# A change to a kernel

A Trainium2 kernel in Tile. Each change is traced through the code before it is run; then its result is given, and at the end why.

## The inputs

From the reference program:

~~~python
D_MODEL = 1024
BATCH = 1
SEQ = 512
DEPTH = 1
GRID_W = 64
CTX_LEN = 256
N_MIX_GROUPS = 4
D_GROUP = D_MODEL // N_MIX_GROUPS
D_MIX = N_MIX_GROUPS * D_GROUP
A_HEADS = 4
A_QK = 32
A_V = D_GROUP // A_HEADS
Q_BLOCK = 128
ROPE_BASE = 10000.0
B_HEADS = 4
B_DIM = D_GROUP // B_HEADS
WIN_R = 8
WIN_C = 16
POOL_SIZES = (2, 4, 8, 16)
POOL_CH = D_GROUP // len(POOL_SIZES)
HY_CH = D_GROUP
HY_ORDER = 2
HY_SHORT = 3
HY_BANDS = 16
HY_EMB = 1 + 2 * HY_BANDS
HY_HIDDEN = 64
HY_SIN_FREQ = 1.0
HY_MIN_DECAY = math.log(1e-2) / 1.5
HY_MAX_DECAY = math.log(1e-2) / 0.3
D_IN = 2 * A_HEADS * 2 * A_QK + A_HEADS * A_V + 3 * B_HEADS * B_DIM + D_GROUP + (HY_ORDER + 1) * HY_CH
N_EXPERTS = 16
N_EXPERT_GROUPS = 4
TOPK_GROUPS = 1
TOP_K = 2
D_EXPERT = 512
EPS = 1e-6
kernel_name = 'hybrid_diffusion_parallel_heads_moe'
F32 = jnp.float32
_drawn_inputs = setup_inputs
def setup_inputs(seed: int = 0) -> dict:
    key = jax.random.key(seed)
    ks = iter(jax.random.split(key, 40))
    def nrm(shape, s):
        return s * jax.random.normal(next(ks), shape, F32)
    return {
        'x': nrm((BATCH, SEQ, D_MODEL), 1.0),
        'c': nrm((BATCH, D_MODEL), 1.0),
        'ctx': nrm((BATCH, CTX_LEN, D_MODEL), 1.0),
        'c_ctx': nrm((D_MODEL,), 1.0),
        'norm1_g': 1.0 + nrm((DEPTH, D_MODEL), 0.1),
        'norm2_g': 1.0 + nrm((DEPTH, D_MODEL), 0.1),
        'ada_w': nrm((DEPTH, D_MODEL, 6 * D_MODEL), 0.5 * D_MODEL ** -0.5),
        'ada_b': nrm((DEPTH, 6 * D_MODEL), 0.02),
        'w_in': nrm((DEPTH, D_MODEL, D_IN), D_MODEL ** -0.5),
        'w_out': nrm((DEPTH, D_MIX, D_MODEL), D_MIX ** -0.5),
        'a_lambda': nrm((DEPTH, 4, A_QK), 0.1),
        'a_subln_g': 1.0 + nrm((DEPTH, A_V), 0.1),
        'b_rpb': nrm((DEPTH, B_HEADS, 2 * WIN_R - 1, 2 * WIN_C - 1), 0.1),
        'pool_w': nrm((DEPTH, len(POOL_SIZES), POOL_CH, POOL_CH), POOL_CH ** -0.5),
        'pool_scale': 1.0 + nrm((DEPTH, D_GROUP), 0.1),
        'hy_short_w': nrm((DEPTH, HY_SHORT, (HY_ORDER + 1) * HY_CH), 0.5),
        'hy_short_b': nrm((DEPTH, (HY_ORDER + 1) * HY_CH), 0.02),
        'hy_f_w1': nrm((DEPTH, HY_EMB, HY_HIDDEN), HY_EMB ** -0.5),
        'hy_f_b1': nrm((DEPTH, HY_HIDDEN), 0.1),
        'hy_f_w2': nrm((DEPTH, HY_HIDDEN, HY_HIDDEN), HY_HIDDEN ** -0.5),
        'hy_f_b2': nrm((DEPTH, HY_HIDDEN), 0.1),
        'hy_f_w3': nrm((DEPTH, HY_HIDDEN, HY_ORDER * 2 * HY_CH), HY_HIDDEN ** -0.5),
        'hy_f_b3': nrm((DEPTH, HY_ORDER * 2 * HY_CH), 0.1),
        'hy_skip': nrm((DEPTH, HY_ORDER, HY_CH), 0.5),
        'router_w': nrm((D_MODEL, N_EXPERTS), D_MODEL ** -0.5),
        'router_b': nrm((N_EXPERTS,), 0.01),
        'moe_w1': nrm((DEPTH, N_EXPERTS, D_MODEL, D_EXPERT), D_MODEL ** -0.5),
        'moe_w3': nrm((DEPTH, N_EXPERTS, D_MODEL, D_EXPERT), D_MODEL ** -0.5),
        'moe_w2': nrm((DEPTH, N_EXPERTS, D_EXPERT, D_MODEL), D_EXPERT ** -0.5),
        'final_g': 1.0 + nrm((D_MODEL,), 0.1),
    }
def setup_inputs(seed=0):
    import zlib
    import numpy as np
    out = dict(_drawn_inputs(seed))
    spreads = {}
    factors = {'a_lambda': 8.0, 'b_rpb': 32.416, 'a_subln_g': 3.203, 'pool_scale': 3.227}
    for name, (base, spread) in spreads.items():
        noise = np.random.default_rng([zlib.crc32(name.encode()), seed]).standard_normal(out[name].shape)
        drawn = base * np.exp(spread * noise) if base else spread * noise
        out[name] = jnp.asarray(drawn.astype(out[name].dtype))
    for name, factor in factors.items():
        out[name] = (out[name] * factor).astype(out[name].dtype)
    return out
~~~

## The kernel

This version passes the check below. Parts that the changes do not touch are left out, as marked.

~~~python
import math
from contextlib import ExitStack
import concourse.bass as bass
import concourse.tile as tile
from concourse import mybir
from concourse._compat import with_exitstack
F32 = mybir.dt.float32
F32R = mybir.dt.float32r
I32 = mybir.dt.int32
AF = mybir.ActivationFunctionType
ALU = mybir.AluOpType
AX = mybir.AxisListType
PSUM = bass.MemoryType.PSUM
# ... lines 14 to 20 left out
NS = NE + ND
NX = 8
# ... lines 23 to 32 left out
C_TOK = 768
C_BEF = 772
C_VAL = 788
C_KEY = 796
NC_A = 812
OOB = 1024.0
HALF = 0.49609375
W_WIN = (0, 8, 24, 32)
@with_exitstack
def tile_hybrid_block(ctx, tc, ins, out):
    nc = tc.nc
    V, A, G, T, SY = nc.vector, nc.scalar, nc.gpsimd, nc.tensor, nc.sync
    def open_pool(name, side=None, space=None):
        st = ExitStack()
        kw = {"space": space} if space is not None else {"reuse_waits": "tile"}
        if side is not None:
            kw["side"] = side
        return st.enter_context(tc.tile_pool(name=name, bufs=1, **kw)), st
    def classes(pool, *sizes):
        def get(shape, dt, name, bufs=None):
            n = 4 * math.prod(shape[1:])
            for size, cnt in sizes:
                if n <= size:
                    return pool.tile(shape, dt, tag=f"c{size}", name=name, bufs=cnt)
            raise ValueError(name)
        return get
    def f(ap):
        return ap.bitcast(F32)
    def split(hi, lo, src, eng=None):
        A.copy(hi, src)
        (eng or V).tensor_sub(lo, src, f(hi))
    def mm3(ps, a, b, start, stop):
        T.matmul(ps, a[0], b[0], start=start, stop=False)
        T.matmul(ps, a[0], b[1], start=False, stop=False)
        T.matmul(ps, a[1], b[0], start=False, stop=stop)
    cst, _s = open_pool("cst", "left")
    ctx.enter_context(_s)
    rawp, _s = open_pool("rawp", "left")
    ctx.enter_context(_s)
    wsp, _s = open_pool("wsp", "left")
    ctx.enter_context(_s)
    dr = ctx.enter_context(tc.tile_pool(name="dr", bufs=1, space=DRAM))
    NRAW, NWH = 2, 2
    class Weights:
# ... lines 77 to 83 left out
                t = pool.tile([128, 2048], F32, tag=tag, name="raw", bufs=2)
                self.ld[i] = SY.dma_start(t, self.srcs[i][0])
                self.raw[i] = t
        def split(self, upto):
            for i in range(len(self.hi), min(upto, len(self.srcs))):
                self.load(i + 1)
                if not self.srcs[i][1]:
                    self.hi[i] = None
                    continue
                hi = wsp.tile([128, 2048], F32R, tag="wh", name="wh", bufs=NWH)
                lo = wsp.tile([128, 2048], F32R, tag="wl", name="wl", bufs=NWH)
                if len(self.srcs[i]) > 2:
                    self.srcs[i][2](self.raw[i])
                split(hi, lo, self.raw[i], self.srcs[i][1])
                self.hi[i] = [hi, lo]
# ... lines 99 to 101 left out
        def get(self, i):
            self.load(i + 1 + self.ahead)
            self.split(i + 1)
            if self.hi[i] is None:
                return self.raw[i]
            return self.hi[i]
    def behind(ins, first, sync=True):
        kind = mybir.DependencyClass.Sync if sync else mybir.DependencyClass.NoSync
        tc.add_manual_dep(ins.ins, first.ins.name, mybir.DependencyInfo(kind, mybir.DependencyReason.DATA),
                          reason="load order")
    def run(g):
        for _ in g:
# ... lines 114 to 136 left out
    tokid = ca[:, C_TOK:C_TOK + 4]
# ... lines 138 to 150 left out
    epsb = cst.tile([128, 1], F32, name="epsb")
# ... lines 152 to 161 left out
    rowd = dr.tile([4, 1024], F32, name="rowd")
    xld = dr.tile([512, 1024], F32, name="xld")
# ... lines 164 to 166 left out
    def xbank(name, shape=(128, 512)):
        return psx.tile(list(shape), F32, tag="x", name=name, bufs=2)
    def jbank(name, shape=(128, 512)):
        return psx.tile(list(shape), F32, tag="j", name=name, bufs=2)
    def tbank(name, shape=(128, 512)):
        return pst.tile(list(shape), F32, tag="t", name=name, bufs=4)
# ... lines 173 to 176 left out
        return htp.tile(shape, F32R, tag=f"h{i}", name=name, bufs=1)
# ... lines 178 to 180 left out
        A.activation(dst, ssq, AF.Sqrt, scale=1.0 / n, bias=epsb)
        V.reciprocal(dst, dst)
    def load_x(src, nt, first=None):
# ... lines 184 to 219 left out
        V.tensor_scalar(u, p, bias, None, op0=ALU.add)
        V.tensor_scalar(k, u, TWO_PI_INV, MAGIC, op0=ALU.mult, op1=ALU.add)
        V.tensor_scalar(k, k, MAGIC, None, op0=ALU.subtract)
# ... lines 223 to 229 left out
        T.matmul(p, w1s, zt, start=True, stop=True)
# ... lines 231 to 300 left out
    def ada1():
        for c in range(8):
# ... lines 303 to 308 left out
            wv = [t_.rearrange("p (k n) -> p k n", k=8) for t_ in w]
# ... lines 310 to 322 left out
    def modulate(xs, vi):
        nt = len(xs)
        n = nt * 128
        for k in range(8):
# ... lines 327 to 330 left out
            if vi == 0:
                hi, lo = hT[0][k // 4][:, k % 4, :], hT[1][k // 4][:, k % 4, :]
            else:
                hi, lo = hC[0][:, k, :], hC[1][:, k, :]
# ... lines 335 to 376 left out
    srcs, at = [(ins["w_in"][GS[0]], G)], {GS[0]: 0}
    for g, nx in zip(GS, GS[1:] + (None,)):
# ... lines 379 to 387 left out
        at[i, c] = len(srcs)
# ... lines 389 to 419 left out
    def proj_T(g, with_ctx, use, get=None):
# ... lines 421 to 477 left out
        A.activation(u, hb, AF.Identity, scale=shw[:, 6 + ct:7 + ct], bias=shb[:, ct:ct + 1])
# ... lines 479 to 592 left out
    def use_aqk(dst, rope, scale=1.0):
# ... lines 594 to 640 left out
    def attnA():
        avs = aw([128, 6, 256], F32, "av")
        SY.dma_start(avs, avd.rearrange("(j p) c -> p j c", p=128))
        tiles = [(h, qt) for h in range(4) for qt in range(4)]
        qk, ss, st = {}, {}, {}
        def load(h):
            qs = aw([96, 2, 512], F32R, "qst")
            ks = aw([96, 2, 768], F32R, "kst")
            for cmp in range(2):
                r0 = h * 64 + cmp * 32
# ... lines 651 to 667 left out
        def soft(ti, h, qt):
# ... lines 669 to 672 left out
            for cmp in range(2):
                s = ss.pop((h, qt, cmp))
                V.tensor_reduce(ml[:, cmp:cmp + 1], s[:, 0:768], axis=AX.X, op=ALU.min)
                A.activation(e[:, cmp, :], s[:, 0:768], AF.Exp, scale=-1.0, bias=ml[:, cmp:cmp + 1],
                             accum_out=ml[:, 2 + cmp:3 + cmp])
# ... lines 678 to 688 left out
        def outp(h, qt):
# ... lines 690 to 709 left out
            if qt == 3 and h % 2 == 1:
                os_ = st["os"]
# ... lines 712 to 746 left out
        A.activation(q, pl, AF.Copy, scale=-0.125)
# ... lines 748 to 755 left out
    def use_pool(m, pl, pc):
# ... lines 757 to 776 left out
        def fin():
# ... lines 778 to 780 left out
            A.activation(o.rearrange("p (c r) -> p r c", r=8), p.rearrange("p (r c) -> p r c", r=8), AF.Copy,
                         scale=psc[:, m:m + 1])
# ... lines 783 to 791 left out
        for i, _ in enumerate(proj_N(5, put_v(bvd, pw), pw)):
# ... lines 793 to 801 left out
    def attnB():
# ... lines 803 to 820 left out
        tiles = [(h, qt) for h in range(4) for qt in range(4)]
        ld, sB, st = {}, {}, {}
        def load(hp):
# ... lines 824 to 830 left out
            cs_ = slice(hp * 128, hp * 128 + 128)
# ... lines 832 to 834 left out
        def load_bias(h):
            bias = b1[h] if h < 2 else bw([128, 4, 256], F32, "bias", 2)
            SY.dma_start(bias, ins["bias"][h])
            ld["b", h] = bias
        def scores(h, qt):
            bq, bk, _, _ = ld[h // 2]
# ... lines 841 to 851 left out
        for ti, (h, qt) in enumerate(tiles):
# ... lines 853 to 858 left out
            _, _, bv, bvx = ld[h // 2]
            bias = ld["b", h]
# ... lines 861 to 928 left out
    def wo_unit(w, half, j, kh, ks):
# ... lines 930 to 934 left out
        xv = xl[j][:, half * 512:(half + 1) * 512]
# ... lines 936 to 947 left out
        for half in range(2):
# ... lines 949 to 952 left out
        for half in range(2):
# ... lines 954 to 958 left out
    for _ in range(3):
        next(wo_)
    for i, _ in enumerate(fillB):
# ... lines 962 to 983 left out
    T.matmul(p, ones, rsum, start=True, stop=True)
# ... lines 985 to 988 left out
    V.scalar_tensor_tensor(sc2b, sc2b, 1.0, n2b, op0=ALU.add, op1=ALU.mult)
# ... lines 990 to 1003 left out
    def rnorm(j):
        xv = xl[j]
        s1 = we([128, 1024], F32, "xsq")
        r = rs2[:, j:j + 1]
        A.activation(s1, xv, AF.Square, accum_out=r)
# ... lines 1009 to 1016 left out
        for n in range(2):
            cs_ = slice(n * 512, n * 512 + 512)
# ... lines 1019 to 1024 left out
    for n, (j, half) in enumerate(units):
# ... lines 1026 to 1032 left out
    exw = rt_.tile([128, 1], F32, name="exw")
# ... lines 1034 to 1040 left out
    def mp(shape, dt, name):
        tag, n = MB[name]
        return mo_.tile(shape, dt, tag=tag, name=name, bufs=n)
    def small(shape, name, dt=F32):
        return rs_.tile(shape, dt, name=name)
    fl = lambda t: t.rearrange("p a b -> p (a b)")
    jg = lambda t: t.rearrange("p j (g a) -> p (j g) a", a=4)
    b4 = lambda t: t[:, None, :].to_broadcast([128, 4, 16])
    mx = small([128, 4, 1], "r_mx")
    V.tensor_reduce(mx, lg, axis=AX.X, op=ALU.max)
    sco = small([128, 4, 16], "r_sc")
    V.tensor_tensor(sco, lg, mx.to_broadcast([128, 4, 16]), op=ALU.subtract)
    last_act = A.activation(sco, sco, AF.Exp)
    behind(put_h[3](), last_act, False)
    wp_s.close()
    V.tensor_reduce(mx, sco, axis=AX.X, op=ALU.add)
    V.reciprocal(mx, mx)
    V.tensor_tensor(sco, sco, mx.to_broadcast([128, 4, 16]), op=ALU.mult)
    sel = small([128, 4, 16], "r_sel")
    V.tensor_tensor(sel, sco, b4(rbias), op=ALU.add)
# ... lines 1061 to 1066 left out
    V.tensor_reduce(fl(gs), pr, axis=AX.X, op=ALU.max)
    def ranks(dst, src, n, nm):
        t = small([128, n, 4, 2, 4], "rk" + nm)
        o = src[:, :, None, :].to_broadcast([128, n, 4, 4])
        m = src[:, :, :, None].to_broadcast([128, n, 4, 4])
        V.tensor_tensor(t[:, :, :, 0, :], o, m, op=ALU.is_equal)
        V.tensor_tensor(t[:, :, :, 1, :], o, m, op=ALU.is_gt)
        V.tensor_tensor(t[:, :, :, 0, :], t[:, :, :, 0, :], bef[:, None].to_broadcast([128, n, 4, 4]), op=ALU.mult)
        V.tensor_reduce(dst, t.rearrange("p n m a b -> p (n m) (a b)"), axis=AX.X, op=ALU.add)
# ... lines 1076 to 1080 left out
    V.tensor_scalar(gm, grk.rearrange("p j (g o) -> p (j g) o", o=1), 0.5, None, op0=ALU.is_lt)
    oh = small([128, 2, 4, 16], "r_oh")
    for k in range(2):
        V.scalar_tensor_tensor(jg(oh[:, k]), jg(erk), float(k), gm.to_broadcast([128, 16, 4]), op0=ALU.is_equal,
                               op1=ALU.mult)
# ... lines 1086 to 1088 left out
    T.matmul(pc_, ones, fl(M), start=True, stop=True)
    pp_ = xbank("ppos", (128, 64))
    T.matmul(pp_, ltri, fl(M), start=True, stop=True)
    tot = pc_.rearrange("p (j e) -> p j e", j=4)
    cnt = small([128, 16], "r_cnt")
    V.tensor_reduce(cnt, tot.rearrange("p j e -> p e j"), axis=AX.X, op=ALU.add)
    key = small([128, 16], "r_key")
    V.scalar_tensor_tensor(key, cnt, 16.0, ekey, op0=ALU.mult, op1=ALU.add)
    cmp_ = small([128, 16, 16], "r_cmp")
    V.tensor_tensor(cmp_, key[:, None, :].to_broadcast([128, 16, 16]),
                    key[:, :, None].to_broadcast([128, 16, 16]), op=ALU.is_gt)
    rk = small([128, 16], "r_rk")
    V.tensor_reduce(rk, cmp_, axis=AX.X, op=ALU.add)
# ... lines 1102 to 1105 left out
    V.tensor_scalar(un, rk, ND_LO - 0.5, -2.0, op0=ALU.is_gt, op1=ALU.mult)
    V.scalar_tensor_tensor(un, rk, NE - NSM - 0.5, un, op0=ALU.is_gt, op1=ALU.add)
    tb = small([128, 16], "r_tb")
    V.scalar_tensor_tensor(tb, rk, -HALF, wn, op0=ALU.add, op1=ALU.add)
# ... lines 1110 to 1118 left out
    def place(get, base, op):
        s_ = get([128, 4, 16], F32, "p_s")
        v_ = get([128, 4, 16], F32, "p_v")
        V.scalar_tensor_tensor(s_, pos, 1.0 / 128.0, b4(base), op0=ALU.mult, op1=ALU.add)
        V.scalar_tensor_tensor(v_, pos, -1.0 / 64.0, b4(un), op0=ALU.mult, op1=op)
        V.tensor_mul(s_, s_, v_)
        t_ = get([128, 2, 4, 16], F32, "p_t")
        V.tensor_tensor(t_, oh, s_[:, None].to_broadcast([128, 2, 4, 16]), op=ALU.mult)
        sk = get([128, 8], F32, "p_sk")
        V.tensor_reduce(sk.rearrange("p (k j) -> p k j", k=2), t_, axis=AX.X, op=ALU.add)
        q_ = get([128, 8], F32, "p_q")
        V.tensor_scalar(q_, sk, MAGIC, None, op0=ALU.add)
        V.tensor_scalar(q_, q_, MAGIC, None, op0=ALU.subtract)
        r_ = get([128, 8], F32, "p_r")
        V.tensor_sub(r_, sk, q_)
        V.tensor_scalar(r_, r_, 128.0, 128.0 * HALF, op0=ALU.mult, op1=ALU.add)
        return q_, r_
    def spread(ohp, q_, r_, msk, k4, nt):
        o = V.tensor_tensor(ohp[:, k4], iota[:, None, :].to_broadcast([128, 4, 128]),
                        r_[:, k4, None].to_broadcast([128, 4, 128]), op=ALU.is_equal)
        V.tensor_tensor(msk[:, k4], iota[:, None, 0:nt].to_broadcast([128, 4, nt]),
                        q_[:, k4, None].to_broadcast([128, 4, nt]), op=ALU.is_equal)
        return o
    def lookup(p, ohp, oht, msk, val, k4, after=None, vafter=None):
        nt, nv = msk.shape[2], val.shape[2]
        o = V.tensor_tensor(oht[:, k4], msk[:, k4, None, :].to_broadcast([128, 4, nv, nt]),
                        val[:, k4, :, None].to_broadcast([128, 4, nv, nt]), op=ALU.mult)
        if vafter is not None:
            behind(o, vafter, False)
        for i in range(k4.start, k4.stop):
            m = T.matmul(fl(p), ohp[:, i, :], oht[:, i].rearrange("p a b -> p (a b)"), start=(i == 0), stop=(i == 7))
            if after is not None:
                behind(m, after, False)
        return m
    vid = ca[:, C_VAL:C_VAL + 8].rearrange("p (a b) -> p a b", b=1)
    rget = lambda shape, dt, name: small(shape, name, dt)
    q_, r_ = place(rget, tb, ALU.is_gt)
    ohp = mp([128, 8, 128], F32R, "ohp")
# ... lines 1157 to 1159 left out
    halves = (slice(0, 4), slice(4, 8))
    for k4 in halves:
        crit = spread(ohp, q_, r_, msk, k4, NS)
        pid_end = lookup(pid, ohp, oht[0], msk, vid, k4)
    ids = small([128, 1, NS], "r_ids", I32)
    V.tensor_scalar(ids, pid, OOB, None, op0=ALU.add)
    NXG = 2
    order = [0, 1, 8, 9, 2, 10, 3, 11, 4, 12, 5, 13, 6, 14, 7, 15]
    tiles = []
    for s in order:
        for q in range(2 if ND_LO <= s < ND_LO + ND else 1):
            col = s + q + (s > ND_LO) + (s > ND_LO + 1)
            tiles.append((s, q, s >= NE - NSM or (s == ND_LO + 1 and q == 1), col))
    rows_of = lambda k: 64 if tiles[k][2] else 128
# ... lines 1174 to 1176 left out
    tab = {"ids": ids}
    def gather(xg, tix, rows=128):
        return G.indirect_dma_start(out=xg[0:rows], out_offset=None, in_=hld[:, :],
                                    in_offset=bass.IndirectOffsetOnAxis(ap=tab["ids"][0:rows, 0, tix:tix + 1], axis=0),
                                    bounds_check=511, oob_is_err=False)
    for i in range(NXG):
        gin = gather(xgs[i], tiles[i][3], rows_of(i))
    gate = small([128, 2, 4], "r_gate")
    tt = small([128, 2, 4, 16], "r_tt")
    behind(V.tensor_tensor(tt, oh, sco[:, None].to_broadcast([128, 2, 4, 16]), op=ALU.mult), crit, False)
    V.tensor_reduce(gate, tt, axis=AX.X, op=ALU.add)
# ... lines 1188 to 1190 left out
    V.tensor_tensor(gate, gate, gsum[:, None, :].to_broadcast([128, 2, 4]), op=ALU.mult)
    vg = small([128, 8, 2], "r_vg")
# ... lines 1193 to 1195 left out
    V.tensor_copy(vg[:, :, 0], f(ghi))
    V.tensor_sub(vg[:, :, 1], gatef, f(ghi))
    pgt = jbank("pgt", (128, 2, NS))
    for k4 in halves:
        lookup(pgt, ohp, oht[1], msk, vg, k4, pid_end, crit)
    gsl = small([128, NS], "r_gsl")
    A.copy(gsl, pgt[:, 0, :])
    gsl_op = V.tensor_add(gsl, gsl, pgt[:, 1, :])
    tab["gsl"] = gsl
    behind(V.tensor_tensor(cmp_, rk[:, None, :].to_broadcast([128, 16, 16]),
                           iota[:, 0:16, None].to_broadcast([128, 16, 16]), op=ALU.is_equal), crit, False)
    V.tensor_tensor(cmp_, cmp_, iota[:, None, 0:16].to_broadcast([128, 16, 16]), op=ALU.mult)
    eos = small([128, 16], "r_eos")
    V.tensor_reduce(eos, cmp_, axis=AX.X, op=ALU.add)
    eosi = small([128, 16], "r_eosi", I32)
    behind(G.tensor_copy(eosi, eos), gin, False)
    cap = small([128, 16], "r_cap")
    behind(V.tensor_scalar(cap, un, -64.0, None, op0=ALU.mult), crit, False)
    cd = small([128, 16], "r_cd")
    V.tensor_sub(cd, cnt, cap)
    nx = small([128, 16], "r_nx")
    V.tensor_scalar(nx, cd, 0.5, None, op0=ALU.is_gt)
    for th in (128.5, 256.5):
        V.scalar_tensor_tensor(nx, cd, th, nx, op0=ALU.is_gt, op1=ALU.add)
    xi = small([128, 16], "r_xi")
    zz = small([128, 16], "r_zz")
    V.memset(zz, 0.0)
    V.tensor_tensor_scan(xi, nx, zz, 0.0, op0=ALU.add, op1=ALU.add)
    nxi = small([128, 1], "r_nxi", I32)
    V.tensor_copy(nxi, xi[:, 15:16])
    psx_s.close()
    psm, psm_s = open_pool("psm", None, PSUM)
    rc_, rc_s = open_pool("rc", "left")
    ring = ([(r2_, "r2", NR2)] * (NR2 - 2) + [(rb_, "rb", NRB)] * NRB + [(rx_, "rx", NRX)] * NRX +
            [(rawp, "raw", NRAW)] * NRAW + [(r2_, "r2", NR2)] * 2)
    rot = [0]
    def ring_tile(name):
        pool, tag, n = ring[rot[0] % len(ring)]
        rot[0] += 1
        return pool.tile([128, 2048], F32, tag=tag, name=name, bufs=n)
    mw = ins["moe_w"]
    mwr = mw.rearrange("e c p n -> (e c p) n")
    g2b = rb_.tile([128, 1024], F32, tag="gb", name="g2b", bufs=1)
    SY.dma_start(g2b, rowd[3].partition_broadcast(128))
    def x_prep(xg, get, small=False):
        if small:
            xT = get([128, 8, 2, 64], F32R, "xTs")
        else:
            xT = [get([128, 8, 128], F32R, f"xT{q}") for q in range(2)]
        r = 64 if small else 128
        for g in range(2):
            p = psm.tile([128, 4, r], F32, tag="tp", name="tpx", bufs=2)
            for i in range(4):
                k = g * 4 + i
                T.transpose(p[:, i, :], xg[0:r, k * 128:(k + 1) * 128], ident[0:r, 0:r])
            k4 = slice(g * 4, g * 4 + 4)
            if small:
                split(xT[:, k4, 0, :], xT[:, k4, 1, :], p)
            else:
                split(xT[0][:, k4, :], xT[1][:, k4, :], p)
        if small:
            return xT.rearrange("p k a b -> p k (a b)")
        return xT
    def mm(st, ps, x, k, w, start, stop):
        if st["small"]:
            T.matmul(ps, x[:, k, :], w[0], start=start, stop=False)
            T.matmul(ps, x[:, k, :], w[1], start=False, stop=stop)
        else:
            mm3(ps, [t[:, k, :] for t in x], w, start, stop)
    def up(st, c, w):
        if c == 0:
            tag, n = st.get("pt", ("h", 2))
            st["ph"] = psm.tile([128, 2, 512], F32, tag=tag, name="h", bufs=n)
        wv = [t_.rearrange("p (k n) -> p k n", k=4) for t_ in w]
        for i in range(4):
            k = (c // 2) * 4 + i
            mm(st, st["ph"][:, c % 2, :], st["xT"], k, [v[:, i, :] for v in wv], k == 0, k == 7)
    def act(st, tix, get):
        ph = st["ph"]
        r = 128
        if st["small"]:
            r = 64
            sb = get([64, 2, 512], F32, "hsum")
            A.copy(sb, ph[64:128])
            V.tensor_add(sb, ph[0:64], sb)
            ph = sb
        hs = get([r, 512], F32, "hs")
        A.activation(hs, ph[:, 0], AF.Silu)
        V.scalar_tensor_tensor(hs, hs, tab["gsl"][0:r, tix:tix + 1], ph[:, 1], op0=ALU.mult, op1=ALU.mult)
        st["hs"] = hs
    def act_t(st, get):
        r = 64 if st["small"] else 128
        p = psm.tile([128, 4, r], F32, tag="tp", name="tph", bufs=2)
        for i in range(4):
            T.transpose(p[:, i, :], st["hs"][:, i * 128:(i + 1) * 128], ident[0:r, 0:r])
        if st["small"]:
            hx = get([128, 4, 2, 64], F32R, "hxs")
            split(hx[:, :, 0, :], hx[:, :, 1, :], p)
            st["hx"] = hx.rearrange("p k a b -> p k (a b)")
# ... lines 1295 to 1303 stand in the diff
            for n in range(2):
                mm(st, st["py"][:, n, :], st["hx"], fk, [v[:, i, n * 512:(n + 1) * 512] for v in wv], fk == 0, fk == 3)
    def finish(st, tix, get, parts=1):
        r = 64 if st["small"] else 128
        ysb = get([r, 1024], F32, "ysb")
        py = st["py"]
        pf = py.rearrange("p a b -> p (a b)")
        w = 1024 // parts
        for n in range(parts):
            cs_ = slice(n * w, n * w + w)
            if st["small"]:
                A.copy(ysb[:, cs_], pf[64:128, cs_])
                V.tensor_add(ysb[:, cs_], pf[0:64, cs_], ysb[:, cs_])
                V.tensor_mul(ysb[:, cs_], ysb[:, cs_], g2b[0:64, cs_])
            else:
                V.tensor_mul(ysb[:, cs_], pf[:, cs_], g2b[:, cs_])
        G.indirect_dma_start(out=xld[:, :],
                             out_offset=bass.IndirectOffsetOnAxis(ap=tab["ids"][0:r, 0, tix:tix + 1], axis=0),
# ... lines 1322 to 1332 stand in the diff
    ups = lambda s: [(t, c + d) for c in (0, 2) for t in of(s) for d in range(2)]
    downs = lambda s: [(t, c) for t in of(s) for c in (4, 5)]
    steps = ups(order[0])
    for n, s in enumerate(order):
        if n + 1 < NE:
            steps += ups(order[n + 1])
        steps += downs(s)
    first = [steps.index((t, 0)) for t in range(len(tiles))]
    chunks = []
    last_use = {}
    for i, (t, c) in enumerate(steps):
        k = (tiles[t][0], c)
        if k not in chunks:
            chunks.append(k)
        last_use[k] = i
    eids = {}
    wq = {}
    flight = []
    def paced(ins):
        if len(flight) >= 3:
            tc.add_manual_dep(ins.ins, flight[-3].ins.name,
# ... lines 1354 to 1362 stand in the diff
        else:
# ... lines 1364 to 1391 stand in the diff
                            last_sub[:] = [o]
                        if n < NW and eng is V:
                            behind(o, gsl_op, False)
            wq[k] = w
            n += 1
    sts = [{"small": t[2]} for t in tiles]
    prepped = [0]
    def prep_next():
        k = prepped[0]
        if k < len(tiles):
            sts[k]["xT"] = x_prep(xgs[k % NXG], mp, tiles[k][2])
            if k + NXG < len(tiles):
                gather(xgs[k % NXG], tiles[k + NXG][3], rows_of(k + NXG))
            prepped[0] += 1
    NDN = 2
    dup = mo_.tile([128, 2, 64], F32, name="dup")
    V.tensor_copy(dup, ident[:, None, 0:64].to_broadcast([128, 2, 64]))
    idf = small([128, NDN], "d_id")
    dense, ohd = [], []
    def dense_ids():
        for i in range(NDN):
            st, tix = sts[len(tiles) - NDN + i], tiles[len(tiles) - NDN + i][3]
            if st["small"]:
                t_ = small([128, 1], "d_t")
                V.tensor_copy(t_, ids[:, 0, tix:tix + 1])
                p = psm.tile([128, 1], F32, tag="tp", name="dup", bufs=2)
                T.matmul(p, fl2(dup), t_, start=True, stop=True)
                V.tensor_copy(idf[:, i:i + 1], p)
            else:
                V.tensor_copy(idf[:, i:i + 1], ids[:, 0, tix:tix + 1])
            ohd.append(mo_.tile([128, 512], F32R, name=f"ohd{i}"))
            for j in range(4):
# ... lines 1424 to 1451 stand in the diff
            prep_next()
        if c < 4:
            up(st, c, wq[k])
# ... lines 1455 to 1568 stand in the diff
    rx_s.close()
    r2_s.close()
    psm_s.close()
def _consts():
    import numpy as np
    f32 = np.float32
    c = {}
    pos = np.arange(S)
    t_of = (pos % 8) * 64 + pos // 8
    ca = np.zeros((128, NC_A), f32)
    i = np.arange(128)
    ca[:, C_ID:C_ID + 128] = np.eye(128)
    for m in range(128):
        if m % 32 < 16:
            ca[m + 16, C_ROT + m] = -1.0
        else:
            ca[m - 16, C_ROT + m] = 1.0
    ca[:, C_BONE:C_BONE + 128] = (i[:, None] // 64 == i[None, :] // 64) / 64.0
    ca[:, C_ONES:C_ONES + 128] = 1.0
    ca[:, C_LT:C_LT + 128] = i[:, None] < i[None, :]
    ca[:, C_IOTA:C_IOTA + 128] = i[None, :]
    ca[:, C_TOK:C_TOK + 4] = i[:, None] + 128 * np.arange(4)[None, :]
    ca[:, C_BEF:C_BEF + 16] = (np.arange(4)[None, :] < np.arange(4)[:, None]).reshape(16)
    key = 15.0 - np.arange(16)
    key[0:2] = (2e6, 1e6)
    ca[:, C_KEY:C_KEY + 16] = key
    va = np.zeros((128, 2, 4), f32)
    va[:] = (i[:, None] + 128 * np.arange(4)[None, :] - OOB)[:, None, :]
    ca[:, C_VAL:C_VAL + 8] = va.reshape(128, 8)
    c["ca"] = ca
    inv = f32(10000.0) ** (-np.arange(8, dtype=f32) / f32(8))
    row = (t_of // 64).astype(f32)
    col = (t_of % 64).astype(f32)
    ang = np.concatenate([row[:, None] * inv, col[:, None] * inv], axis=-1).astype(f32)
    cs = np.stack([np.cos(ang), np.sin(ang)], 0).astype(f32)
    c["rope"] = np.ascontiguousarray(cs[:, :, i % 16].transpose(2, 0, 1))
    t = np.arange(S, dtype=f32)
    par = np.concatenate([np.arange(0, S, 2), np.arange(1, S, 2)])
    tn = (t / f32(S - 1)).astype(f32)
    bands = np.linspace(1e-4, 15, 16, dtype=f32)
    ang = (f32(2.0 * math.pi / S) * t[:, None] * bands[None, :]).astype(f32)
    z = np.concatenate([tn[:, None], np.cos(ang), np.sin(ang)], axis=-1).astype(f32)
    c["zt"] = np.ascontiguousarray(z[par].T)
    lo, hi = math.log(1e-2) / 1.5, math.log(1e-2) / 0.3
    deltas = np.abs(np.linspace(lo, hi, 256, dtype=f32))
    dec = np.exp(-tn[:, None] * deltas).astype(f32)
    c["dec"] = np.ascontiguousarray(dec[par].reshape(4, 128, 256).transpose(1, 0, 2))
    s = np.arange(256, dtype=np.float64)
# ... lines 1617 to 1619 left out
    mats = [np.cos(we), np.cos(wo), np.sin(we), np.sin(wo), np.cos(we).T, np.sin(we).T]
# ... lines 1621 to 1630 left out
    for w in (2, 4, 8, 16):
        cnt.append(np.clip(ti + w // 2, 0, S) - np.clip(ti - w // 2, 0, S))
    ic = (f32(1.0) / np.stack(cnt, 0).astype(f32)).astype(f32)
    c["icnt"] = np.ascontiguousarray(ic.repeat(64, axis=0).reshape(2, 128, S).transpose(1, 0, 2))
    return c
def _layout(inp):
# ... lines 1637 to 1645 left out
    colf = lambda a: a.reshape(-1, 128).T
# ... lines 1647 to 1674 left out
    d["fg"] = g["final_g"]
    rpb = np.pad(g["b_rpb"][0], ((0, 0), (0, 1), (0, 1)), constant_values=-BIG)
    bias = np.zeros((4, 128, 4, 256), f32)
    q = np.arange(128)
    kk = np.arange(256)
    for qt in range(4):
# ... lines 1681 to 1688 left out
        bias[:, :, qt, :] = rpb[:, i0, i1]
    d["bias"] = bias
# ... lines 1691 to 1696 left out
def kernel(**inputs):
# ... lines 1698 to 1705 left out
    for name, a in data.items():
        arrays[f"in_{name}_dram"] = a
        aps[name] = nc.dram_tensor(f"in_{name}_dram", a.shape, _mybir.dt.from_np(a.dtype), kind="ExternalInput").ap()
# ... lines 1709 to 1714 left out
~~~

## The check

Each version is built for the chip and then run in the instruction-level simulator with its race detector on. The run must end, and the outputs must be finite and agree with the reference within bounds. A version can fail by a data race, a semaphore race, a deadlock, NaN or inf, wrong values, a read of memory that it has not written, or a refusal by the build. The simulator fills memory that was never written with NaN and refuses most reads of bytes that still belong to an earlier tile. Tile gives a tile its slot at its first write; tiles of one tag take their slots in the order in which the code first writes them, while other ready work may be reordered; a deadlock over slots is found when the kernel is built.

## Change 1, to the kernel above

~~~diff
--- before.py
+++ after.py
@@ -1295,9 +1295,15 @@
         else:
             st["hx"] = [get([128, 4, 128], F32R, f"hx{q}") for q in range(2)]
             split(st["hx"][0], st["hx"][1], p)
-    def down(st, c, w):
+    def down(st, c, w, k_=None):
         if c == 4:
             st["py"] = psm.tile([128, 2, 512], F32, tag="y", name="y", bufs=1)
+        if k_ in byc:
+            wv = [k4v(t_) for t_ in w]
+            for cs_ in cuts(k_):
+                for i in range(4):
+                    mm(st, st["py"][:, c - 4, cs_], st["hx"], i, [v[:, i, cs_] for v in wv], i == 0, i == 3)
+            return
         wv = [t_.rearrange("p (k n) -> p k n", k=2) for t_ in w]
         for i in range(2):
             fk = (c - 4) * 2 + i
@@ -1322,11 +1328,11 @@
                              in_=ysb, in_offset=None, bounds_check=511, oob_is_err=False, compute_op=ALU.add)
     NW = 4
     AHEAD = 3
-    LAST, NLAST = 2, 1
+    LAST, WL = 2, 10
     NPO = 1
     WC = 1280
     def w_moe(i):
-        i %= NW
+        i = (i + 2) % NW
         pool, x, n = (wsp, "", NWH) if i < NWH else (rc_, "2", NW - NWH)
         return [pool.tile([128, 2048], F32R, tag=q + x, name=q, bufs=n) for q in ("wh", "wl")]
     of = lambda s: [t for t, x in enumerate(tiles) if x[0] == s]
@@ -1354,9 +1360,11 @@
                               mybir.DependencyInfo(mybir.DependencyClass.Sync, mybir.DependencyReason.DATA),
                               reason="loads in flight")
         flight.append(ins)
-    def pieces(k):
-        n = LAST if chunks.index(k) >= len(chunks) - NLAST else 1
-        return [slice(i * 2048 // n, (i + 1) * 2048 // n) for i in range(n)]
+    byc = chunks[-2:]
+    def cuts(k):
+        n = LAST if k == chunks[-1] else 1
+        return [slice(i * 512 // n, (i + 1) * 512 // n) for i in range(n)]
+    k4v = lambda t: t.rearrange("p (k n) -> p k n", k=4)
     def load_w(t, s, c):
         if s < 2:
             src = mw[s, c]
@@ -1364,28 +1372,46 @@
             if s not in eids:
                 eids[s] = SY.value_load(eosi[0:1, s:s + 1], min_val=0, max_val=NE - 1)
             src = mw[bass.ds(eids[s], 1), c].rearrange("e p n -> p (e n)")
-        for cs_ in pieces((s, c)):
-            paced(SY.dma_start(t[:, cs_], src[:, cs_]))
+        if (s, c) not in byc:
+            paced(SY.dma_start(t, src))
+            return
+        src = mw[bass.ds(eids[s], 1), 4:6].rearrange("e c p (k n) -> p (e c) k n", k=2)
+        for cs_ in cuts((s, c)):
+            o = (c - 4) * 512
+            for i in range(2):
+                ld = SY.dma_start(k4v(t)[:, 2 * i:2 * i + 2, cs_], src[:, i, :, o + cs_.start:o + cs_.stop])
+            paced(ld)
     loads = [k for k in chunks if k[0] < 2] + [k for k in chunks if k[0] > 1]
     raws = {}
     last_sub = []
+    def load_next():
+        kl = loads[len(raws)]
+        raws[kl] = ring_tile("mw")
+        load_w(raws[kl], *kl)
     def ensure(m):
         n = len(wq)
         while n <= m:
             k = chunks[n]
             while k not in raws:
-                kl = loads[len(raws)]
-                raws[kl] = ring_tile("mw")
-                load_w(raws[kl], *kl)
+                load_next()
             t, w = raws[k], w_moe(n)
-            for ps in pieces(k):
-                ci = A.copy(w[0][:, ps], t[:, ps])
+            cs = cuts(k)
+            for ps in cs:
+                if len(cs) == 1:
+                    v = [t] + w
+                    wc = (0, 0, 2048, 0)[n] if n < NW else WC
+                    end = 2048
+                else:
+                    v = [k4v(x)[:, :, ps] for x in [t] + w]
+                    end = ps.stop - ps.start
+                    wc = WL * end // 16
+                ci = A.copy(v[1], v[0])
                 if n < 4:
                     behind(ci, last_act, False)
-                wc = ps.start + ((0, 0, 2048, 0)[n] if n < NW else WC * (ps.stop - ps.start) // 2048)
-                for eng, cs_ in ((V, slice(ps.start, wc)), (G, slice(wc, ps.stop))):
-                    if cs_.start < cs_.stop:
-                        o = eng.tensor_sub(w[1][:, cs_], t[:, cs_], f(w[0][:, cs_]))
+                for eng, e in ((V, slice(0, wc)), (G, slice(wc, end))):
+                    if e.start < e.stop:
+                        q = [x[..., e] for x in v]
+                        o = eng.tensor_sub(q[2], q[0], f(q[1]))
                         if n == 3:
                             behind(o, gin, False)
                         if eng is V:
@@ -1424,28 +1450,111 @@
                 V.tensor_scalar(ohd[i][:, j * 128:(j + 1) * 128], iota, float(128 * j), idf[:, i:i + 1], op0=ALU.add,
                                 op1=ALU.is_equal)
     fl2 = lambda t: t.rearrange("p a b -> p (a b)")
-    def dense_y(st, get):
-        i = len(dense)
-        oh_ = ohd[i]
-        pf = fl2(st["py"])
-        y = get([128, 1024], F32, "ysb")
-        hi, lo = get([128, 1024], F32R, "yhi"), get([128, 1024], F32R, "ylo")
-        for n in range(2):
-            cs_ = slice(n * 512, n * 512 + 512)
-            o = V.tensor_mul(y[:, cs_], pf[:, cs_], g2b[:, cs_])
-            if i == 0:
-                behind(o, last_sub[0], False)
-            split(hi[:, cs_], lo[:, cs_], y[:, cs_])
-        dense.append((oh_, hi, lo))
+    def dense_y(st, get, n, cs):
+        if n == 0:
+            st["yd"] = [get([128, 1024], *x) for x in ((F32, "ysb"), (F32R, "yhi"), (F32R, "ylo"))]
+        for c in cs:
+            cs_ = slice(n * 512 + c.start, n * 512 + c.stop)
+            y, hi, lo = [t[:, cs_] for t in st["yd"]]
+            V.tensor_mul(y, st["py"][:, n, c], g2b[:, cs_])
+            split(hi, lo, y)
+    fin = []
+    half = lambda t, i: t[:, (i % 2) * 1024:(i % 2) * 1024 + 1024]
+    H = [slice(0, 512), slice(512, 1024)]
+    def reload(xvs):
+        for j in range(4):
+            SY.dma_start(xvs[j], xld[j * 128:(j + 1) * 128, :])
+    def delta(p, j, i, n, c):
+        for q in range(2):
+            T.matmul(p[:, c], ohd[i][:, j * 128:(j + 1) * 128], dst[i]["yd"][1 + q][:, n * 512 + c.start:n * 512 + c.stop],
+                     start=(i == 0 and q == 0), stop=(i == NDN - 1 and q == 1))
+    def gather_half(j, p, n):
+        V.tensor_add(xvs[j][:, H[n]], p, xvs[j][:, H[n]])
+        A.activation(os_[j][:, H[1]], xvs[j][:, H[n]], AF.Square, accum_out=r0[j][:, n:n + 1])
+        if n == 0:
+            G.tensor_mul(os_[j][:, H[0]], xvs[j][:, H[0]], fg[:, H[0]])
+    def overflow():
+        big2 = [ring_tile("fin") for _ in range(5)]
+        xvs = [half(big2[j // 2], j) for j in range(4)]
+        os_ = [half(big2[2 + j // 2], j) for j in range(4)]
+        fg = half(big2[4], 0)
+        r0 = [cst.tile([128, 2], F32, name=f"xr{j}") for j in range(4)]
+        fin.extend([big2, xvs, os_, fg, r0])
+        SY.dma_start(fg, ins["fg"].partition_broadcast(128))
+        reload(xvs)
+        with tc.If(nxv > 0):
+            ov_, ov_s = open_pool("over", "left")
+            big = {"owh": (wsp, "wh", NWH), "owl": (wsp, "wl", NWH)}
+            def ow(shape, dt, name):
+                pool, tag, n = big.get(name, (ov_, name, 1))
+                return pool.tile(shape, dt, tag=tag, name=name, bufs=n)
+            xe = ow([128, NX], F32, "xe")
+            xc = ow([128, 16], F32, "xc")
+            for i in range(NX):
+                V.tensor_scalar(xc, xi, float(i) + 0.5, None, op0=ALU.is_lt)
+                V.tensor_reduce(xe[:, i:i + 1], xc, axis=AX.X, op=ALU.add)
+            V.tensor_scalar_min(xe, xe, 15.0)
+            wi = ow([128, NX, 6], F32, "wi")
+            for i in range(6):
+                V.tensor_scalar(wi[:, :, i], xe, 768.0, 128.0 * i, op0=ALU.mult, op1=ALU.add)
+            V.tensor_tensor(wi, wi, tokid[:, 0:1, None].to_broadcast([128, NX, 6]), op=ALU.add)
+            wix = ow([128, NX, 6], I32, "wix")
+            V.tensor_copy(wix, wi)
+            xb = ow([128, 16], F32, "xb")
+            V.tensor_sub(xb, xi, nx)
+            V.scalar_tensor_tensor(xb, cap, -1.0 / 128.0, xb, op0=ALU.mult, op1=ALU.add)
+            V.tensor_scalar(xb, xb, -HALF, None, op0=ALU.add)
+            q_, r_ = place(ow, xb, ALU.is_le)
+            ohx = ow([128, 8, 128], F32R, "ohx")
+            mskx = ow([128, 8, NX], F32, "mskx")
+            px = []
+            for nm, val in (("i", vid), ("g", vg)):
+                o_ = ow([128, 8, val.shape[2], NX], F32R, "ox" + nm)
+                p = psm.tile([128, val.shape[2], NX], F32, tag="tp", name="px" + nm, bufs=2)
+                for k4 in halves:
+                    if nm == "i":
+                        spread(ohx, q_, r_, mskx, k4, NX)
+                    lookup(p, ohx, o_, mskx, val, k4)
+                px.append(p)
+            tab["ids"] = ow([128, 1, NX], I32, "idx")
+            V.tensor_scalar(tab["ids"], px[0], OOB, None, op0=ALU.add)
+            tab["gsl"] = ow([128, NX], F32, "gsx")
+            A.copy(tab["gsl"], px[1][:, 0, :])
+            V.tensor_add(tab["gsl"], tab["gsl"], px[1][:, 1, :])
+            xo = ow([128, 1024], F32, "xo")
+            V.memset(xo, 0.0)
+            for i in range(NX):
+                st = {"small": False, "pt": ("y", 1)}
+                gather(xo, i)
+                st["xT"] = x_prep(xo, ow)
+                for c in range(6):
+                    t = big2[2]
+                    G.indirect_dma_start(out=t, out_offset=None, in_=mwr,
+                                         in_offset=bass.IndirectOffsetOnAxis(ap=wix[:, i, c:c + 1], axis=0))
+                    w = [ow([128, 2048], F32R, q) for q in ("owh", "owl")]
+                    split(w[0], w[1], t)
+                    if c == 4:
+                        act(st, i, ow)
+                        act_t(st, ow)
+                    (up if c < 4 else down)(st, c, w)
+                finish(st, i, ow)
+            ov_s.close()
+            reload(xvs)
     dense_ids()
     nxv = nc.values_load(nxi[0:1, 0:1], min_val=0, max_val=NX)
+    iov = steps.index((len(tiles) - 1, 4))
     cidx = {k: i for i, k in enumerate(chunks)}
     for i, (t, c) in enumerate(steps):
         k = (tiles[t][0], c)
         m = cidx[k]
+        if i == iov:
+            while len(raws) < len(loads):
+                load_next()
+            rc_s.close()
+            overflow()
         ensure(m)
         for d in range(1, 2):
-            if m + d < len(chunks) and (m + d < NW or last_use[chunks[m + d - NW]] < i):
+            if m + d < len(chunks) - 2 * (i < iov) and (m + d < NW or last_use[chunks[m + d - NW]] < i):
                 ensure(m + d)
         st = sts[t]
         while prepped[0] < len(tiles) and first[prepped[0]] <= i + AHEAD:
@@ -1455,114 +1564,49 @@
         else:
             if c == 4:
                 act_t(st, mp)
-            down(st, c, wq[k])
+            down(st, c, wq[k], k)
         if c == 3:
             act(st, tiles[t][3], mp)
-        if c == 5:
+        if k in byc:
+            dense_y(st, mp, c - 4, cuts(k))
+        elif c == 5:
             if t < len(tiles) - NDN:
                 finish(st, tiles[t][3], mp)
             else:
-                dense_y(st, mp)
-    xv2 = [ring_tile("xv") for _ in range(2)]
-    xvs = [xv2[j // 2][:, (j % 2) * 1024:(j % 2) * 1024 + 1024] for j in range(4)]
-    def reload():
+                for n in range(2):
+                    dense_y(st, mp, n, cuts(k))
+    big2, xvs, os_, fg, r0 = fin
+    dst = sts[len(tiles) - NDN:]
+    whole = slice(0, 512)
+    pd0 = []
+    for j in range(4):
+        if j % 2 == 0:
+            ph = psm.tile([128, 2, 512], F32, tag="h", name="pd", bufs=2)
+        pd0.append(ph[:, j % 2])
+    for i in range(NDN):
         for j in range(4):
-            SY.dma_start(xvs[j], xld[j * 128:(j + 1) * 128, :])
-    def delta(j, i):
-        if i == 0:
-            pds[j] = psm.tile([128, 2, 512], F32, tag="h", name="pd", bufs=2)
-        oh_, hi, lo = dense[i]
-        for n in range(2):
-            for q, y in enumerate((hi, lo)):
-                T.matmul(pds[j][:, n], oh_[:, j * 128:(j + 1) * 128], y[:, n * 512:n * 512 + 512],
-                         start=(i == 0 and q == 0), stop=(i == NDN - 1 and q == 1))
-    pds = {}
-    for j in range(2):
-        delta(j, 0)
-    fg = ring_tile("fg")[:, 0:1024]
-    SY.dma_start(fg, ins["fg"].partition_broadcast(128))
-    reload()
-    rc_s.close()
-    with tc.If(nxv > 0):
-        ov_, ov_s = open_pool("over", "left")
-        big = {"owr": (rawp, "raw", NRAW), "owh": (wsp, "wh", NWH), "owl": (wsp, "wl", NWH)}
-        def ow(shape, dt, name):
-            pool, tag, n = big.get(name, (ov_, name, 1))
-            return pool.tile(shape, dt, tag=tag, name=name, bufs=n)
-        xe = ow([128, NX], F32, "xe")
-        xc = ow([128, 16], F32, "xc")
-        for i in range(NX):
-            V.tensor_scalar(xc, xi, float(i) + 0.5, None, op0=ALU.is_lt)
-            V.tensor_reduce(xe[:, i:i + 1], xc, axis=AX.X, op=ALU.add)
-        V.tensor_scalar_min(xe, xe, 15.0)
-        wi = ow([128, NX, 6], F32, "wi")
-        for i in range(6):
-            V.tensor_scalar(wi[:, :, i], xe, 768.0, 128.0 * i, op0=ALU.mult, op1=ALU.add)
-        V.tensor_tensor(wi, wi, tokid[:, 0:1, None].to_broadcast([128, NX, 6]), op=ALU.add)
-        wix = ow([128, NX, 6], I32, "wix")
-        V.tensor_copy(wix, wi)
-        xb = ow([128, 16], F32, "xb")
-        V.tensor_sub(xb, xi, nx)
-        V.scalar_tensor_tensor(xb, cap, -1.0 / 128.0, xb, op0=ALU.mult, op1=ALU.add)
-        V.tensor_scalar(xb, xb, -HALF, None, op0=ALU.add)
-        q_, r_ = place(ow, xb, ALU.is_le)
-        ohx = ow([128, 8, 128], F32R, "ohx")
-        mskx = ow([128, 8, NX], F32, "mskx")
-        px = []
-        for nm, val in (("i", vid), ("g", vg)):
-            o_ = ow([128, 8, val.shape[2], NX], F32R, "ox" + nm)
-            p = psm.tile([128, val.shape[2], NX], F32, tag="tp", name="px" + nm, bufs=2)
-            for k4 in halves:
-                if nm == "i":
-                    spread(ohx, q_, r_, mskx, k4, NX)
-                lookup(p, ohx, o_, mskx, val, k4)
-            px.append(p)
-        tab["ids"] = ow([128, 1, NX], I32, "idx")
-        V.tensor_scalar(tab["ids"], px[0], OOB, None, op0=ALU.add)
-        tab["gsl"] = ow([128, NX], F32, "gsx")
-        A.copy(tab["gsl"], px[1][:, 0, :])
-        V.tensor_add(tab["gsl"], tab["gsl"], px[1][:, 1, :])
-        g2b = ow([128, 1024], F32, "g2o")
-        SY.dma_start(g2b, rowd[3].partition_broadcast(128))
-        xo = ow([128, 1024], F32, "xo")
-        V.memset(xo, 0.0)
-        for i in range(NX):
-            st = {"small": False, "pt": ("y", 1)}
-            gather(xo, i)
-            st["xT"] = x_prep(xo, ow)
-            for c in range(6):
-                t = ow([128, 2048], F32, "owr")
-                G.indirect_dma_start(out=t, out_offset=None, in_=mwr,
-                                     in_offset=bass.IndirectOffsetOnAxis(ap=wix[:, i, c:c + 1], axis=0))
-                w = [ow([128, 2048], F32R, q) for q in ("owh", "owl")]
-                split(w[0], w[1], t)
-                if c == 4:
-                    act(st, i, ow)
-                    act_t(st, ow)
-                (up if c < 4 else down)(st, c, w)
-            finish(st, i, ow)
-        ov_s.close()
-        reload()
-    A.activation(exw, epsb, AF.Sqrt)
-    fi_, fi_s = open_pool("fin", "left")
+            delta(pd0[j], j, i, 0, whole)
     for j in range(4):
-        xv = xvs[j]
-        for i in range(0 if j > 1 else 1, NDN):
-            delta(j, i)
-        V.tensor_add(xv, fl2(pds[j]), xv)
-        r = cst.tile([128, 1], F32, tag="xr", name="xr", bufs=4)
-        o = fi_.tile([128, 1024], F32, tag="o", name="o", bufs=4)
-        A.activation(o, xv, AF.Square, accum_out=r)
+        gather_half(j, pd0[j], 0)
+    pd1 = []
+    for j in range(4):
+        if j == 2:
+            ph = psm.tile([128, 2, 512], F32, tag="h", name="pd", bufs=2)
+        pd1.append(psm.tile([128, 512], F32, tag="tp", name="pd", bufs=2) if j < 2 else ph[:, j % 2])
+        delta(pd1[j], j, 0, 1, whole)
+    A.activation(exw, f(dst[-1]["yd"][1][:, 1023:1024]), AF.Sqrt, scale=0.0, bias=epsb)
+    for j in range(4):
+        for i in range(1, NDN):
+            delta(pd1[j], j, i, 1, whole)
+    for j in range(4):
+        gather_half(j, pd1[j], 1)
+        r, o = r0[j][:, 0:1], os_[j]
+        V.tensor_add(r, r, r0[j][:, 1:2])
         rstd_of(r, r, 1024.0)
-        for n in range(2):
-            cs_ = slice(n * 512, n * 512 + 512)
-            if j < NPO:
-                A.activation(o[:, cs_], xv[:, cs_], AF.Copy, scale=r)
-                G.tensor_mul(o[:, cs_], o[:, cs_], fg[:, cs_])
-            else:
-                V.scalar_tensor_tensor(o[:, cs_], xv[:, cs_], r, fg[:, cs_], op0=ALU.mult, op1=ALU.mult)
-            SY.dma_start(out[j * 128:(j + 1) * 128, cs_], o[:, cs_])
-    fi_s.close()
+        A.activation(o[:, H[0]], o[:, H[0]], AF.Copy, scale=r)
+        V.scalar_tensor_tensor(o[:, H[1]], xvs[j][:, H[1]], r, fg[:, H[1]], op0=ALU.mult, op1=ALU.mult)
+        for h in H:
+            SY.dma_start(out[j * 128:(j + 1) * 128, h], o[:, h])
     mo_s.close()
     rs_s.close()
     rb_s.close()
~~~

### Trace

1. Inventory, in diff order.
   - `down` gains `k_` and a branch over `byc`: PSUM tag `y`, weights viewed as k=4.
   - `LAST, WL = 2, 10`; `w_moe` is rotated by 2 over `wsp` and `rc_`.
   - `pieces` becomes `byc`, `cuts` and `k4v`. `load_w` has a split load for the last two chunks.
   - `load_next` is factored out. `ensure` uses views `v` and a new `wc`.
   - `dense_y` works per half and keeps `st["yd"]`.
   - New: `half`, `H`, `gather_half`, `overflow` (five ring tiles, the `tc.If`); `reload` and `delta` are rewritten.
   - The main loop calls `overflow` at `iov`, and rc_ closes there.
   - The tail uses `pd0` and `pd1` in tags `h` and `tp`; pool `fin` is gone.

2. Chunk numbering. `steps` ends with ups(order[15]), downs(order[14]), downs(order[15]). With 16 slots of 6 chunks there are 96: 88..91 are ups of slot 15, 92 and 93 are downs of slot 7, and 94 and 95 are (15,4) and (15,5). `of(15)` gives one tile provided slot 15 is outside the two-tile range. The line `s >= NE - NSM` marks the last slots as small. So `iov` is the step before the last.

3. Weight slots. Chunk 0: (0+2)%4=2, so `rc_`; chunk 1: 3, `rc_`; chunks 2 and 3 give 0 and 1, `wsp`. Chunk 93: 95%4=3, `rc_`; 94: 0, `wsp`; 95: 1, `wsp`. Does anything use rc_ after `rc_s.close()` at iov? The matmuls of chunk 93 were written at step iov-1, and both later chunks are in `wsp`. The prefetch guard `len(chunks) - 2 * (i < iov)` stops 94 from being ensured early; the close is clean because 94 and 95 take no `rc_` slot. `owh` and `owl` rotate the same two `wsp` slots; their former holders 90 and 91 have had their last use in ups of slot 15.

4. Split of the low part. n=0,1,3: wc=0, all on G. n=2: wc=2048, all on V, and the G slice 2048:2048 is skipped. Middle: V takes 0:1280 and G 1280:2048. Chunk 94 has one cut and takes the flat path. Chunk 95: ps=0:256, end=256, wc=10*256//16=160, so V does 0:160 and G 160:256 of a [128,4,256] view; the second ps is alike. All 2048 columns are covered, and the copy covers every `v[1]`. All operands are SBUF, so G is legal.

5. The load for (15,4). `mw[ds, 4:6]` rearranged has shape [128, 2, 2, 1024]. For i=0 the destination is k 0:2 and for i=1 it is k 2:4, columns `o`=0..511. For (15,5), o=512, cuts 0:256 and 256:512. Row block k=2i+kk matches `fk = (c - 4) * 2 + i` of the old layout, and the 512 columns go to output bank c-4. Is the merge of `e` with `c` possible? e has size one, and the previous expression already merges a size-one e with n of non-matching stride. `eids[15]` is set just above, since s is at least 2. Only the second DMA of each pair is paced, but the readers depend on both through the tile.

6. `down` in the new branch. c=4: bank 0, i=0..3, start at 0 and stop at 3: a full contraction over 512. c=5: bank 1, columns 0:256, then 256:512. The second group's start clears the bits of the whole bank. Does that hurt the first group? It has ended with i=3, and the Trainium skill's PSUM page says only bits are cleared and bytes stay. Nothing later adds to it, so the values survive. In the overflow `k_` is None, which is not in `byc`, so the old path runs.

7. `dense_y`. The tile of slot 7 at c=5 does n=0 (allocates yd) and n=1. The last tile allocates at c=4 (n=0) and fills bank 1 at c=5 with two cuts. All 1024 columns of hi and lo are written. For small tiles both halves of 64 rows are kept, and `dup` doubles the ids, so the sum happens in the one-hot matmul. `yhi` and `ylo` for two tiles live together, as the former `dense` list also required. V takes one PSUM input and one SBUF input.

8. What does the early overflow move past? `reload(xvs)` reads `xld`: every tile below len-2 has called `finish` before iov, and the last two never scatter. Inside the If `reload(xvs)` repeats after the overflow scatters. `tab["ids"]` and `tab["gsl"]` are overwritten there; later readers would be gather, act and finish. The last tile's c=3 `act` has run, all preparation ran earlier, and `finish` is not called again. `g2b` is now the `rb_` tile, written before the loop. `nxv` is set before the call.

9. Ring slots, a deadlock question. At iov the loads for 94 and 95 are written, then fin tiles 96..100. Tile 96+q takes the ring entry of 96+q-L, where L=NR2+NRB+NRX+NRAW. Chunks up to 93 have had their raw readers written. A stall needs fin to displace 94 or 95 before their split, that is L of 6 or less. NR2, NRB and NRX are on left-out lines; NRAW is 2 and NR2 at least 2. This stays open, though a ring that short looks unlikely.

10. `big2[2]` is first written inside the If and later outside as `os_[0]`. Could a skipped branch lose the wait on the old holder? The dependency and slot tracking belong to Tile. The earlier form reused space the same way: rc_, then `over` inside the If, then `fin`. Contents do not carry over either: `os_` H[1] is written by Square, and H[0] by `G.tensor_mul`, before any read. The `over` pool has lost `g2o`, so space shrinks.

11. Tail PSUM. pd0 uses two `h` tiles, four separate banks; each bank has start at i=0,q=0 and stop at i=1,q=1. `gather_half(j, pd0[j], 0)` is written before pd1's `h` tile at j=2, so that slot frees. pd1[0:2] take the two `tp` slots at 2 KiB each, within the tag. In each pd1 bank i=0 opens and i=1 closes, with no other start in that bank between.

12. Norm. Square over H[0] fills r0 column 0 and over H[1] column 1; they are added, then `rstd_of` scales by 1/1024. H[0] = x*fg from G, then scaled by r; H[1] = x*r*fg on V overwrites the Square scratch. G reads xvs H[0] after V's add, and V's n=1 add touches H[1] only. The `exw` activation reads column 1023 of yhi, written by the last cut; with scale 0.0 it gives sqrt(eps), finite. `f` is still the bitcast helper.

13. Names: `overflow` reads `xi`, `nx`, `cap`, `vid`, `vg` and `mwr` without assigning them. `gather_half` and `delta` read outer `xvs`, `os_`, `fg`, `r0` and `dst`, all bound before their calls. `half` is rebound only after the loops printed above that used it. Pool closes stay nested.

14. Weighing: no line leads to a fault. The riskiest access is the set of fin ring tiles allocated while raws 94 and 95 are unsplit. It is helped by all chunks up to 93 being split already, but the ring length is unseen. Next is the reuse of `wsp` and `big2[2]` across the If. The forecast is a pass, with a slot deadlock as the chief alternative.

Verdict before the run: it passes the check (chance of passing: 75 in 100).

### Result

The version passed the check.

## Why change 1 passed

A near version deadlocked:

~~~text
DeadlockException: Deadlock detected!
Tile pd_8063 (needed by I-8064, InstMatmult from kernel.py::1467) is waiting for a slot of tag 'h' of pool 'psm' (bufs=2); all of that tag's slots are held by pd_8027, pd_8028.
Tile owh_6783 (needed by I-6672, BassTileConditionalBlock from kernel.py::1483) is waiting for a slot of tag 'wh' of pool 'wsp' (bufs=2); all of that tag's slots are held by wh_6639, wh_6649.
If the tiles on a line above must be live at the same time, raise bufs= for their tag or give some of them another tag.
  line 1750, in kernel: with _tile.TileContext(nc, schedule_with_timeline_sim=True) as tc:
~~~

From that version to this one:

~~~diff
--- before.py
+++ after.py
@@ -1385,4 +1385,8 @@
     raws = {}
     last_sub = []
+    def load_next():
+        kl = loads[len(raws)]
+        raws[kl] = ring_tile("mw")
+        load_w(raws[kl], *kl)
     def ensure(m):
         n = len(wq)
@@ -1390,7 +1394,5 @@
             k = chunks[n]
             while k not in raws:
-                kl = loads[len(raws)]
-                raws[kl] = ring_tile("mw")
-                load_w(raws[kl], *kl)
+                load_next()
             t, w = raws[k], w_moe(n)
             cs = cuts(k)
@@ -1546,11 +1548,13 @@
         k = (tiles[t][0], c)
         m = cidx[k]
+        if i == iov:
+            while len(raws) < len(loads):
+                load_next()
+            rc_s.close()
+            overflow()
         ensure(m)
         for d in range(1, 2):
             if m + d < len(chunks) - 2 * (i < iov) and (m + d < NW or last_use[chunks[m + d - NW]] < i):
                 ensure(m + d)
-        if i == iov:
-            rc_s.close()
-            overflow()
         st = sts[t]
         while prepped[0] < len(tiles) and first[prepped[0]] <= i + AHEAD:
~~~

The easiest place to break is tag `wh` of `wsp`, with `bufs=NWH` = 2. `w_moe` sends chunks 94 and 95 to `wsp`: (94+2)%4=0 and (95+2)%4=1. `overflow` takes `owh` and `owl` from the same slots.

The passing version runs `overflow()` under `if i == iov:` before `ensure(m)`. The slots are then held by chunks 90 and 91, whose last matmuls, in the ups of slot 15, are already written. Before iov, `len(chunks) - 2 * (i < iov)` keeps 94 out.

The near version had the same guard but called `ensure(m)` and `ensure(m + d)` first at iov. That wrote chunks 94 and 95 into both slots, while their readers in `down` came after the conditional block. The message fits: `owh_6783`, needed by BassTileConditionalBlock I-6672, waits on `wh_6639` and `wh_6649`, likely those two chunks. The `pd_8063` line is likely downstream: the held pd tiles need the last tile's `yd`, which comes after the block.

The `load_next()` loop puts raws 94 and 95 in the ring before the fin tiles, so the early overflow keeps the ring order. What happens without that loop is not run. The deciding rule, tiles of a tag taken in written order and held until their readers finish, comes from the check's statement and the message.

On a chip. No chip run of this version is shown, and a pass in the simulator leaves that open.

The trace in hindsight. Step 3 decided it: 93 maps to `rc_`, 94 and 95 to `wsp`, and 90 and 91 are finished when `owh` is written. It did not state the other half, that `overflow()` stands before `ensure(m)`, so 94 and 95 come after the block. Step 14 ranked the ring above this `wsp` reuse, while the near version failed in `wsp`.

Step 9 recounts correctly: the last fin tile is 100, so a ring of 6 or fewer would be needed, but NR2, NRB and NRX are left out. Step 10 rested on Tile's tracking and on the earlier form. Step 13's claim about pool nesting rests partly on left-out lines. For this configuration, the result settles the doubts of steps 9 and 10 as far as the checker goes.

To carry over. When a conditional block that needs all the slots of a shared tag is moved into a pipelined loop, list the tiles holding those slots at that point and check that every reader of each is written before the block, prefetched tiles included.
